# Two-block network: attention, gated feed-forward, convolution, retention and gated recurrence layers

A Trainium2 kernel in Tile, and a series of changes to it. Each change is traced through the code, then its result is given.

The kernel keeps eight activation tiles of 128 × 512 in SBUF and runs two layers of attention with a gated feed-forward part, then two layers that mix convolution, retention and a gated recurrence. The products with weights split each fp32 operand into a float32r high part and a remainder, and `mm3` adds three passes in PSUM; `pair` forms two feed-forward products from seven half-size ones. A `Recorder` collects every operation with its dependencies, `order` simulates the engines and the slots of the lanes "raw", "whi", "wlo", "m", "s" and "p", and `issue` emits the operations in that order. Weights arrive by DMA on the sync queue, ScalarE, VectorE and GpSimd split and combine them, and TensorE multiplies. The tile framework sets the semaphores and gives each lane's tiles their slots.

## The inputs

The reference program's inputs, by name, type and shape:

~~~text
x: float32 [1, 512, 1024]
positions: int32 [512]
attn_norm_g: float32 [2, 1024]
w_in: float32 [2, 1024, 4352]
q_norm_a: float32 [2, 64]
k_norm_a: float32 [2, 64]
sink_a: float32 [2, 8]
q_norm_b: float32 [2, 64]
k_norm_b: float32 [2, 64]
rel_bias_b: float32 [2, 8, 15, 31]
w_proj_a: float32 [2, 512, 1024]
w_proj_b: float32 [2, 512, 1024]
w_out: float32 [2, 1024, 1024]
ffn_norm_g: float32 [2, 1024]
w_gate: float32 [2, 1024, 2816]
w_up: float32 [2, 1024, 2816]
w_down: float32 [2, 2816, 1024]
c_2: float32 [1, 1024]
positions_2: int32 [1, 512]
w_ada_2: float32 [2, 1024, 6144]
b_ada_2: float32 [2, 6144]
w_in_2: float32 [2, 1024, 8192]
ret_norm_g_2: float32 [2, 512]
hgrn_lb_logits_2: float32 [2, 512]
hgrn_norm_g_2: float32 [2, 512]
conv_w_2: float32 [2, 31, 512]
conv_b_2: float32 [2, 512]
conv_ln_g_2: float32 [2, 512]
conv_ln_b_2: float32 [2, 512]
w_branch_2: float32 [2, 3, 512, 1024]
w_out_2: float32 [2, 1024, 1024]
ln1_g_2: float32 [2, 1024]
ln1_b_2: float32 [2, 1024]
ffn_w_up_2: float32 [2, 1024, 5632]
ffn_conv_w_2: float32 [2, 3, 5632]
ffn_conv_b_2: float32 [2, 5632]
ffn_w_down_2: float32 [2, 2816, 1024]
ln2_g_2: float32 [2, 1024]
ln2_b_2: float32 [2, 1024]
~~~

## The kernel

This version passes the check below. Parts that the changes do not touch are left out, as marked.

~~~python
import heapq
from itertools import islice
from contextlib import ExitStack
import numpy as np
import concourse.bass as bass
from concourse import mybir
F32 = mybir.dt.float32
F32R = mybir.dt.float32r
I32 = mybir.dt.int32
U8 = mybir.dt.uint8
AF = mybir.ActivationFunctionType
ALU = mybir.AluOpType
AX = mybir.AxisListType
PSUM = bass.MemoryType.PSUM
P = 128
S = 512
NT = S // P
D = 1024
KD = D // P
DEPTH = 2
EPS = 1e-6
NEG = -1e30
HD = 64
FF1 = 2816
KF = FF1 // P
RH = 4
LEVELS = (1, 2, 4, 8, 16)
CK = 31
ALPHA = (2.0 * DEPTH) ** 0.25
LN_EPS = 1e-5
TWO_PI_PARTS = (6.28125, 0.0019340515136718750, 1.2554228305816650e-06, 2.8571762179e-11)
# ... lines 32 to 43 left out
def _pairs(u):
    return np.concatenate([u[0::2], u[1::2]], 2)
def _col(v):
    return v.reshape(-1, P).T
def _bc(v):
    return np.broadcast_to(v.reshape(1, -1), (P, v.size))
def _tiles(n, lo=0):
    return [np.arange(lo + i * P, lo + (i + 1) * P) for i in range(n)]
def _a_heads():
    return np.concatenate([np.arange(h * HD, (h + 1) * HD) for g in range(4) for h in (g, 4 + g)])
# ... lines 54 to 86 left out
CHUNK_DECAY = [float((1.0 - 2.0 ** (-5.0 - h)) ** P) for h in range(RH)]
# ... lines 88 to 94 left out
def _prepare(inp):
# ... lines 96 to 101 left out
    for l in range(DEPTH):
# ... lines 103 to 117 left out
        o[f"vec{l}"] = np.concatenate([
# ... lines 119 to 121 left out
            np.tile(a["q_norm_b"][l], 2)[:, None], np.tile(a["k_norm_b"][l], 2)[:, None],
# ... lines 123 to 156 left out
LANES = {"raw": (1024, 4), "whi": (1024, 4), "wlo": (1024, 4), "m": (512, 72), "s": (32, 24), "p": (512, 8)}
WINDOW = 3000
HOP = {"PE": 0.21, "ACT": 0.14, "DVE": 0.13, "POOL": 0.1, "SP": 0.05}
TO = {"PE": 0.06, "ACT": 0.0, "DVE": 0.0, "POOL": 0.11, "SP": 0.05}
ACCUM = 0.1
SLOT = 0.25
LOAD = 0.1113
SAME = 0.12
ADA_LATE = 300
DMA_RATE = 340e3
TAPS = 3
SPARE = 0.3
EARLY = 80
TICK = 3.4133
CUT_O, CUT_D, CUT_N = 4, 1, 4
LEAD = 5
CHUNKS = ((0, 8), (8, 15), (15, 22))
class VTile:
    def __init__(self, lane, shape, dtype, name):
        self.lane, self.shape, self.dtype, self.name = lane, shape, dtype, name
        self.real = None
        self.users = []
        self.writers, self.readers = [], []
        self.left = 0
        self.busy = 0.0
class View:
    def __init__(self, tile, ap, steps=()):
        self.tile, self.ap, self.steps = tile, ap, steps
    def _step(self, f):
        return View(self.tile, f(self.ap), self.steps + (f,))
    def __getitem__(self, i):
        return self._step(lambda a: a[i])
    def rearrange(self, pattern, **kw):
        return self._step(lambda a: a.rearrange(pattern, **kw))
    def bitcast(self, dt):
        return self._step(lambda a: a.bitcast(dt))
    def to_broadcast(self, shape):
        return self._step(lambda a: a.to_broadcast(shape))
# ... lines 195 to 201 left out
    def shape(self):
        return self.ap.shape
    @property
    def size(self):
        return self.ap.free_size()
# ... lines 207 to 213 left out
def _meet(a, b):
    return a[0] < b[1] and b[0] < a[1] and a[2] < b[3] and b[2] < a[3]
def _inside(a, b):
    return b[0] <= a[0] and a[1] <= b[1] and b[2] <= a[2] and a[3] <= b[3]
def _cost(eng, name, args, kw):
    if name == "group":
        return kw["cost"]
    out = kw["out"] if "out" in kw else args[0]
    n = out.size
    if eng == "PE":
        if name == "transpose":
            return LOAD
        cols = args[1].size
        if args[2].ap.dtype == F32R:
            return max(n / 2400 + 0.0134, LOAD)
        return 2 * max(2 * n / 2400 + 0.002, LOAD * cols / P)
    views = [v for v in list(args) + list(kw.values()) if isinstance(v, View)]
    ps = any(v.tile.lane == "p" for v in views)
    aps = sum(isinstance(kw.get(k), View) for k in ("scale", "bias", "scalar", "scalar1", "scalar2"))
    if eng == "ACT":
        return (0.051 if ps else 0.1) + 0.093 * aps + n * 0.000833 + (0.1 if "accum_out" in kw else 0)
    if eng == "POOL":
        return 0.15 + n * 0.004
    if eng == "DVE":
        if name in ("tensor_reduce", "bn_stats"):
            n = kw["in_"].size
        one = name in ("tensor_scalar", "tensor_copy", "memset")
        return 0.069 + 0.06 * aps + n * (0.00052 if one and not ps else 0.00104) + (0.01 if "accum_out" in kw else 0)
    return 0.05
class Engine:
    def __init__(self, rec, ways):
        self.rec, self.ways = rec, ways
# ... lines 246 to 249 left out
SETS = {"Exp": {"exp"}, "Tanh": {"exp", "silu", "sigmoid"}, "Silu": {"silu"}, "Sigmoid": {"sigmoid"},
        "Sin": {"silu"}}
class Recorder:
    def __init__(self, scratch):
        self.scratch, self.stand_ins, self.ops, self.tiles = scratch, {}, [], []
        self.tensor = Engine(self, ("PE",))
        self.vector = Engine(self, ("DVE",))
        self.scalar = Engine(self, ("ACT",))
        self.gpsimd = Engine(self, ("POOL",))
        self.sync = Engine(self, ("SP",))
        self.late = 0
        self.urgent = False
    def tile(self, shape, dtype=F32, lane="m", name="t"):
        key = (tuple(shape), dtype)
        if key not in self.stand_ins:
            self.stand_ins[key] = self.scratch.dram_tensor(f"v{len(self.stand_ins)}", tuple(shape), dtype,
                                                           kind="Internal").ap()
        t = VTile(lane, list(shape), dtype, name)
        self.tiles.append(t)
        return View(t, self.stand_ins[key])
    def add(self, ways, name, args, kw):
# ... lines 271 to 283 left out
        elif name == "any_copy":
            op.ways = [("ACT", "copy", kw), ("DVE", "tensor_copy", kw)]
        elif name == "any_affine":
            op.ways = [("ACT", "activation", dict(out=kw["out"], in_=kw["in_"], func=AF.Identity,
                                                  scale=kw["scale"], bias=kw["bias"])),
                       ("DVE", "tensor_scalar", dict(out=kw["out"], in0=kw["in_"], scalar1=kw["scale"],
                                                     scalar2=kw["bias"], op0=ALU.mult, op1=ALU.add))]
        else:
            op.ways = [(w, name, kw) for w in ways]
        op.ways = [(w, m, _cost(w, m, args, k), k) for w, m, k in op.ways]
        al = {id(v.tile): v.tile for v in views}
        ins = [v for k, v in kw.items() if isinstance(v, View) and k not in ("out", "accum_out")]
        if name == "group":
            ins = [v for a in args for v in a[1:3]]
        else:
            ins += [v for v in (args if "out" in kw else args[1:]) if isinstance(v, View)]
        if name == "copy_predicated":
            ins += outs
        preds = {}
        for v in ins:
# ... lines 304 to 316 left out
        for v in ins:
            v.tile.readers.append((v.box(), op))
        for t in al.values():
            t.users.append(op)
            t.left += 1
        preds.pop(op, None)
        if ways == ("PE",):
            op.rows = (args[0] if name == "group" else args)[1].shape[0]
            if name == "group":
                op.columns = sum(a[0].size * (1 if a[2].ap.dtype == F32R else 4) for a in args) / 2
            else:
                op.columns = outs[0].size * (2 if name == "transpose" else 1 if args[2].ap.dtype == F32R else 4)
        op.tiles = list(al.values())
        op.npred, op.succ, op.ready, op.done = len(preds), [], 0.0, False
        for p, data in preds.items():
            p.succ.append((op, data))
        self.ops.append(op)
        return op
    def order(self):
        ops = self.ops
# ... lines 337 to 393 left out
        while n_sched < len(ops):
# ... lines 395 to 411 left out
            while avail[e]:
# ... lines 413 to 417 left out
                other = [w for w in op.ways if w[0] != e]
                if other and max(free[other[0][0]], now) + other[0][2] < now + way[2]:
                    heapq.heappush(future[e], (max(free[other[0][0]], now + 0.05), pr, i))
                    continue
                if not op.urgent:
                    while soon[e] and ops[soon[e][0][1]].done:
                        heapq.heappop(soon[e])
                    if soon[e] and now < soon[e][0][0] < now + way[2] - SPARE:
                        heapq.heappush(future[e], (soon[e][0][0], pr, i))
                        continue
                wait, hold = now, None
                held = []
                for t in op.tiles:
                    if t.real is not None or t.lane not in LANES:
                        continue
                    sl = slots[t.lane]
                    k = sum(x.lane == t.lane for x in held)
                    if len(sl) <= k or not safe(t):
                        hold = t.lane
                        break
                    wait = max(wait, heapq.nsmallest(k + 1, sl)[k] if k else sl[0])
                    held.append(t)
                    live[t.lane].add(t)
                for t in held:
                    live[t.lane].discard(t)
                if hold is not None:
                    heapq.heappush(parked[hold], (pr, i))
                    continue
                if wait > now + 1e-9:
                    heapq.heappush(future[e], (wait, pr, i))
                    continue
                picked = (op, way)
                break
            if picked is None:
                continue
            op, (_, name, cost, kw) = picked
            op.done = True
            for t in op.tiles:
                if t.real is None and t.lane in LANES:
                    heapq.heappop(slots[t.lane])
                    live[t.lane].add(t)
                    t.real = True
            start = op.start = now; op.cost = cost
            if e == "SP":
                free[e] = start + 0.06
                nb = max(v.size for v in list(op.args) + list(op.kw.values()) if isinstance(v, View)) * 4 * P
                dma[0] = max(dma[0], start) + nb / DMA_RATE
                fin = dma[0] + 2.5
# ... lines 466 to 511 left out
    def issue(self, tc, order):
        nc = tc.nc
        engs = {"PE": nc.tensor, "ACT": nc.scalar, "DVE": nc.vector, "POOL": nc.gpsimd, "SP": nc.sync}
        with ExitStack() as ctx:
            pools = {}
            for n, (_, cap) in LANES.items():
                pools[n] = ctx.enter_context(tc.tile_pool(
                    name=n, bufs=cap, **({"space": PSUM} if n == "p" else {})))
            fixed = ctx.enter_context(tc.tile_pool(name="fixed", bufs=1))
# ... lines 521 to 523 left out
            with tc.manual_schedule():
                for op, e, name, kw in order:
                    for t in op.tiles:
                        if t.real is None:
# ... lines 528 to 530 left out
                            else:
                                t.real = fixed.tile(t.shape, t.dtype, name=f"{t.name}_{count}")
# ... lines 533 to 538 left out
    def slot(self, pool, t, count):
        width = LANES[t.lane][0]
        a = pool.tile([P, width], t.dtype, tag=t.lane, name=f"{t.name}_{count}")
# ... lines 542 to 548 left out
class Net:
    def __init__(self, rec, d, out):
        self.r, self.d, self.out = rec, d, out
        self.bg = iter(())
        self.bg_n = 1
        self.raws, self.ready = [], []
    def m(self, dtype=F32, name="m"):
        return self.r.tile([P, S], dtype, "m", name)
    def s(self, shape, name="s"):
        return self.r.tile(shape, F32, "s", name)
    def ps(self, shape=(P, S), name="ps"):
        return self.r.tile(list(shape), F32, "p", name)
    def const(self, shape, dtype=F32, name="c"):
        return self.r.tile(shape, dtype, "c", name)
    def fetch(self, src, width=1024):
        raw = self.r.tile([P, width], F32, "raw", "raw")
        self.r.sync.dma_start(out=raw, in_=src)
        return raw
    def wunit(self, src, width=1024):
        r = self.r
        raw = self.raws.pop(0) if self.raws else self.fetch(src, width)
        hi = r.tile([P, width], F32R, "whi", "whi")
        lo = r.tile([P, width], F32R, "wlo", "wlo")
# ... lines 572 to 578 left out
    def weight_hi(self, src):
        raw = self.fetch(src)
        hi = self.r.tile([P, 1024], F32R, "whi", "whi")
        self.r.scalar.copy(hi, raw)
        return raw, hi
    def weight_lo(self, unit):
        raw, hi = unit
        lo = self.r.tile([P, 1024], F32R, "wlo", "wlo")
        self.r.vector.any_tt(out=lo, in0=raw, in1=hi.bitcast(F32), op=ALU.subtract)
        return raw, hi, lo
    def mm3(self, out, ahi, alo, bhi, blo, start, stop):
        mm = self.r.tensor.matmul
        mm(out, ahi, bhi, start=start, stop=False)
        mm(out, ahi, blo, start=False, stop=False)
        mm(out, alo, bhi, start=False, stop=stop)
    def side(self, groups, cost):
        self.r.tensor.group(*[m for ms in zip(*groups) for m in ms], cost=cost)
    def mm3s(self, out, ahi, alo, bhi, blo):
        return [(out, ahi, bhi, True, False), (out, ahi, blo, False, False), (out, alo, bhi, False, True)]
    def proj_a(self, ps, unit, kts, ops, start=True, stop=True, off=0, sl=slice(0, S)):
        hi, lo = unit
        n = len(kts)
# ... lines 601 to 604 left out
    def proj(self, dram, ops):
        if self.ready:
            return self.ready.pop(0)
        ps = self.ps()
        self.proj_a(ps, self.wunit(dram), range(KD), ops)
        return ps
# ... lines 611 to 636 left out
    def split(self, hi, lo, src, scale=1.0):
        r = self.r
        r.scalar.activation(out=hi, in_=src, func=AF.Copy, scale=scale)
        if isinstance(scale, float) and scale == 1.0:
            r.vector.any_tt(out=lo, in0=src, in1=hi.bitcast(F32), op=ALU.subtract)
        else:
            r.vector.scalar_tensor_tensor(out=lo, in0=src, scalar=scale, in1=hi.bitcast(F32),
                                          op0=ALU.mult, op1=ALU.subtract)
    def parts(self, src, scale=1.0):
        hi, lo = self.m(F32R, "hi"), self.m(F32R, "lo")
        self.split(hi, lo, src, scale)
        return hi, lo
    def spread(self, r):
        n = r.shape[1]
        pb = self.ps([P, n * P])
        for t in range(n):
            self.r.tensor.matmul(pb[:, t * P:(t + 1) * P], r[:, t:t + 1].to_broadcast([P, P]),
                                 self.ident, start=True, stop=True)
        b = self.r.tile([P, n * P], F32, "m", "spread")
        self.r.vector.any_copy(b, pb)
        return b
    def setup(self, first):
        r, d = self.r, self.d
        self.vec = [self.const([P, V_W], name=f"vec{l}") for l in range(DEPTH)]
        r.sync.dma_start(out=self.vec[0], in_=d["vec0"])
        self.x = [self.m(name=f"x{k}") for k in range(KD)]
        first = list(first)
        for k in range(KD):
            r.sync.dma_start(out=self.x[k], in_=d["x"][:, k, :])
            if k % 2 and first:
                self.raws.append(self.fetch(first.pop(0)))
        self.ident = self.const([P, P], name="ident")
        r.sync.dma_start(out=self.ident, in_=d["ident"])
        self.c = self.const([P, C_W], name="cst")
        r.sync.dma_start(out=self.c, in_=d["cst"])
        for l in range(1, DEPTH):
            r.sync.dma_start(out=self.vec[l], in_=d[f"vec{l}"])
        self.ones = self.const([P, 1], name="ones")
        r.vector.memset(self.ones, 1.0)
    def sincos(self, pos_dram, inv, half, name):
        v = self.r.vector
        n = [P, NT, half]
        pi = self.const([P, NT], I32, name + "p")
        self.r.sync.dma_start(out=pi, in_=pos_dram)
        pf = self.const([P, NT], name=name + "f")
        v.tensor_copy(pf, pi)
        cos = self.const(n, name=name + "c")
        sin = self.const(n, name=name + "s")
        ang, kq = [self.r.tile(n, F32, "m", nm) for nm in ("ang", "kq")]
        v.tensor_tensor(out=ang, in0=pf[:, :, None].to_broadcast(n),
                        in1=inv[:, None, :].to_broadcast(n), op=ALU.mult)
        magic = 12582912.0
        for dst, quarter in ((sin, 0.0), (cos, 0.25)):
            v.tensor_scalar(out=kq, in0=ang, scalar1=float(1.0 / (2.0 * np.pi)), scalar2=quarter,
                            op0=ALU.mult, op1=ALU.add)
            v.tensor_scalar(out=kq, in0=kq, scalar1=magic, scalar2=None, op0=ALU.add)
            v.tensor_scalar(out=kq, in0=kq, scalar1=-magic, scalar2=None, op0=ALU.add)
            src = ang
            for part in TWO_PI_PARTS:
                v.scalar_tensor_tensor(out=dst, in0=kq, scalar=-part, in1=src, op0=ALU.mult, op1=ALU.add)
                src = dst
            if quarter:
                v.tensor_scalar(out=dst, in0=dst, scalar1=float(np.pi / 2), scalar2=None, op0=ALU.add)
            v.tensor_scalar(out=dst, in0=dst, scalar1=3.1415925, scalar2=-3.1415925,
                            op0=ALU.min, op1=ALU.max)
            self.r.scalar.activation(out=dst, in_=dst, func=AF.Sin)
        return cos, sin
    def rms(self, gcol):
        r = self.r
        acc = self.m(name="acc")
        hh = [self.parts(self.x[k], gcol[:, k:k + 1]) for k in range(KD)]
        self.hh = [[h[i] for h in hh] for i in range(2)]
        for k in range(KD):
            sq = acc if k == 0 else self.m(name="sq")
            r.scalar.activation(out=sq, in_=self.x[k], func=AF.Square)
            if k:
                r.vector.any_tt(out=acc, in0=acc, in1=sq, op=ALU.add)
        pt = self.ps([P, NT])
        for t in range(NT):
            r.tensor.matmul(pt[:, t:t + 1], acc[:, t * P:(t + 1) * P], self.ones, start=True, stop=True)
        ms = self.s([P, NT], "ms")
        r.vector.tensor_scalar(out=ms, in0=pt, scalar1=1.0 / D, scalar2=EPS, op0=ALU.mult, op1=ALU.add)
        rs = self.s([P, NT], "r")
        self.rsqrt(rs, ms, [P, NT])
        ep = self.s([P, NT], "ep")
        r.vector.tensor_scalar(out=ep, in0=ms, scalar1=EPS, scalar2=None, op0=ALU.mult)
        return rs, self.spread(rs), ep
    def head_rs(self, ps, nh, ep):
        r = self.r
        ss = self.s([P, NT, nh], "ss")
        for t in range(NT):
            sq = self.r.tile([P, nh * HD], F32, "m", "sq")
# ... lines 729 to 737 left out
    def rope_tab(self, g):
        cos, sin = self.cs1
        both = self.r.tile([P, 2, NT, HD], F32, "m", "rt")
# ... lines 741 to 748 left out
    def rope64(self, z, tab, t, nh):
# ... lines 750 to 752 left out
        ta, tb, q = [r.tile(n, F32, "m", nm) for nm in ("ta", "tb", "qr")]
# ... lines 754 to 771 left out
    def attn_a(self, l, rs, ep):
        r, d = self.r, self.d
        vec = self.vec[l]
        ps = self.proj_b(d[f"wqa{l}"], 512, self.hh)
        if l == 0:
            self.cs1 = self.sincos(d["pos"], self.c[:, C_I32:C_I32 + 32], 32, "r1")
        tq = self.rope_tab(vec[:, V_QA:V_QA + HD])
        tk = self.rope_tab(vec[:, V_KA:V_KA + HD])
        rsq = self.head_rs(ps, 8, ep)
        qr = [self.rope64(ps[t], tq, t, 8).rearrange("p h d -> p (h d)") for t in range(NT)]
        qT = [self.transposed(qr, g) for g in range(4)]
        rsg = self.s([P, NT, 8], "rsg")
        r.vector.tensor_scalar(out=rsg.rearrange("p t (k g) -> p t g k", k=2),
                               in0=rsq.rearrange("p t (g k) -> p t g k", k=2), scalar1=0.125,
                               scalar2=None, op0=ALU.mult)
        ps = self.proj_b(d[f"wka{l}"], 256, self.hh)
        rsk = self.head_rs(ps, 2, ep)
        va = r.tile([P, NT, P], F32, "m", "va")
        kr = []
        for t in range(NT):
            k3 = self.rope64(ps[t][:, :P], tk, t, 2)
            r.vector.any_tt(out=k3, in0=k3, in1=rsk[:, t, :, None].to_broadcast([P, 2, HD]), op=ALU.mult)
            kr.append(k3.rearrange("p h d -> p (h d)"))
            r.scalar.activation(out=va[:, t, :], in_=ps[t][:, P:2 * P], func=AF.Copy, scale=rs[:, t:t + 1])
        kT = self.transposed(kr, 0)
        oa = [[self.m(F32R, "oa") for _ in range(4)] for _ in range(2)]
        for t in range(NT):
            self.attn_a_block(l, t, qT, kT, va, rsg, oa)
        return oa
    def attn_a_block(self, l, t, qT, kT, va, rsq, oa):
# ... lines 802 to 810 left out
        for g in range(4):
# ... lines 812 to 815 left out
            for kv in range(2):
                sc[kv][g] = r.tile([P, nk], F32, "m", "sc")
# ... lines 818 to 850 left out
        for g in range(4):
            c = slice(t * P, (t + 1) * P)
            self.split(oa[0][g][:, c], oa[1][g][:, c], o[:, g * P:(g + 1) * P])
    def qk_b(self, w, js, sc, ep):
        r = self.r
        ps = self.proj_b(w, 512, self.hh)
# ... lines 857 to 864 left out
        return [self.transposed(zs, g, sc, js) for g in range(4)]
    def attn_b(self, l, rb, ep):
        r, d = self.r, self.d
        vec = self.vec[l]
# ... lines 869 to 889 left out
    def attn_b_block(self, l, jb, qT, kT, vA, ob):
# ... lines 891 to 896 left out
        for j in range(4):
# ... lines 898 to 900 left out
            sc = r.tile([P, 2, 256], F32, "m", "scb")
# ... lines 902 to 928 left out
        for j in range(4):
            hi, lo = [ob[i][j].rearrange("p (r c) -> p r c", r=8)[:, :, c0:c0 + 16] for i in range(2)]
            self.split(hi, lo, o[:, j * P:(j + 1) * P].rearrange("p (r c) -> p r c", r=8))
    def gated(self, wg, rb, pu, off, ops):
        r = self.r
        ps = self.proj(wg, self.hh)
        g = self.m(name="g")
        if rb is None:
            r.scalar.activation(out=g, in_=ps, func=AF.Tanh, scale=0.5)
        else:
            r.vector.tensor_tensor(out=g, in0=ps, in1=rb, op=ALU.mult)
            r.scalar.activation(out=g, in_=g, func=AF.Tanh, scale=0.5)
        ps = self.ps()
        self.proj_a(ps, pu, range(4), ops, off=off)
        r.vector.scalar_tensor_tensor(out=g, in0=g, scalar=1.0, in1=ps, op0=ALU.add, op1=ALU.mult)
        return g
    def block1_layer(self, l):
        vec = self.vec[l]
        rs, rb, ep = self.rms(vec[:, V_G1:V_G1 + KD])
        oa = self.attn_a(l, rs, ep)
        if l == 0:
            self.tables()
        ob = self.attn_b(l, rb, ep)
        self.mix1(l, rb, oa, ob)
        rs, rb, ep = self.rms(vec[:, V_G2:V_G2 + KD])
        self.ffn1(l, rb)
    def mix1(self, l, rb, oa, ob):
        r, d = self.r, self.d
        ya = []
        for m in range(KD):
            if m % 2 == 0:
                pu = self.wunit(d[f"wpa{l}"][m // 2])
            ya.append(self.gated(d[f"wga{l}"][m], rb, pu, 4 * (m % 2), oa))
        mix = []
        for m in range(KD):
            if m % 2 == 0:
                pu = self.wunit(d[f"wpb{l}"][m // 2])
            yb = self.gated(d[f"wgb{l}"][m], rb, pu, 4 * (m % 2), ob)
            r.vector.any_tt(out=yb, in0=ya[m], in1=yb, op=ALU.add)
            mix.append(self.parts(yb, 0.5))
        mix = [[a[i] for a in mix] for i in range(2)]
        for m in range(KD):
            ps = self.proj(d[f"wo{l}"][m], mix)
            r.vector.tensor_tensor(out=self.x[m], in0=ps, in1=self.x[m], op=ALU.add)
    def forms(self, gcol, rb):
        v = self.r.vector
        h0, h1 = slice(0, S // 2), slice(S // 2, S)
        b = []
        for k in range(KD):
            t = self.m(name="b")
            v.scalar_tensor_tensor(out=t, in0=self.x[k], scalar=gcol[:, k:k + 1], in1=rb,
                                   op0=ALU.mult, op1=ALU.mult)
            b.append(t)
        f = {n: [] for n in ("b11", "b21", "b22", "t1", "t2", "t3", "t4")}
        def take(a, *names):
            hi, lo = self.parts(a)
            for n, h in zip(names, (h0, h1)):
                if n:
                    f[n].append((hi[:, h], lo[:, h]))
        for k in range(KD // 2):
            u, w = b[k], b[k + KD // 2]
            ta, tb = self.m(name="ta"), self.m(name="tb")
            take(u, "b11", None)
            take(w, "b21", "b22")
            v.any_tt(out=ta[:, h0], in0=u[:, h1], in1=u[:, h0], op=ALU.subtract)
            v.any_tt(out=tb[:, h0], in0=w[:, h1], in1=u[:, h1], op=ALU.subtract)
            v.any_tt(out=ta[:, h1], in0=w[:, h1], in1=ta[:, h0], op=ALU.subtract)
            v.any_tt(out=tb[:, h1], in0=w[:, h0], in1=ta[:, h1], op=ALU.subtract)
            take(tb, "t3", "t4")
            take(ta, "t1", "t2")
        return f
    def pair(self, da, db, f, outs):
        r = self.r
        v = r.vector
        h0, h1 = slice(0, S), slice(S, 2 * S)
        ra, rb = self.fetch(da), self.fetch(db)
        sums = [self.m(name="ws") for _ in range(4)]
        r.late -= EARLY
        sub = r.gpsimd.tensor_tensor
        sub(out=sums[0], in0=rb[:, h0], in1=rb[:, h1], op=ALU.add)
        sub(out=sums[1], in0=sums[0], in1=ra[:, h0], op=ALU.subtract)
        v.any_tt(out=sums[2], in0=ra[:, h0], in1=rb[:, h0], op=ALU.subtract)
        sub(out=sums[3], in0=ra[:, h1], in1=sums[1], op=ALU.subtract)
        whole = [r.tile([P, 1024], F32R, n, n) for n in ("whi", "wlo")]
        self.split(*whole, ra)
        w = {"a11": [a[:, h0] for a in whole], "a12": [a[:, h1] for a in whole]}
        for i in (0, 2):
            two = [r.tile([P, 1024], F32R, n, n) for n in ("whi", "wlo")]
            for j, h in ((1, h1), (0, h0)) if i == 0 else ((0, h0), (1, h1)):
                w[f"s{i + j + 1}"] = [a[:, h] for a in two]
                self.split(*w[f"s{i + j + 1}"], sums[i + j])
        w["a22"] = self.parts(rb[:, h1])
        r.late += EARLY
        half = lambda n: r.tile([P, S // 2], F32, "m", n)
        def mul(a, b):
            out = self.ps([P, S // 2], "pq")
            for k in range(KD // 2):
                c = slice(k * P, (k + 1) * P)
                self.mm3(out, w[a][0][:, c], w[a][1][:, c], *f[b][k], k == 0, k == KD // 2 - 1)
            return out
        def plus(out, a, b):
            v.tensor_tensor(out=out, in0=a, in1=b, op=ALU.add)
            return out
        p1 = half("p1")
        r.scalar.copy(p1, mul("a11", "b11"))
        u2 = plus(half("u2"), mul("s2", "t2"), p1)
        u3 = plus(half("u3"), mul("s3", "t3"), u2)
        p5 = mul("s1", "t1")
        plus(outs[3], p5, u3)
        plus(u2, p5, u2)
        plus(outs[0], mul("a12", "b21"), p1)
        plus(outs[1], mul("s4", "b22"), u2)
        plus(outs[2], mul("a22", "t4"), u3)
    def ffn1(self, l, rb):
        r, d = self.r, self.d
        v = r.vector
        h0, h1 = slice(0, S // 2), slice(S // 2, S)
        f = None
        for lo, hi in CHUNKS:
            uu = []
            for m in range(lo, hi):
                g, t = self.m(name="g"), self.m(name="t")
                if m < LEAD:
                    ps = self.proj(d[f"wg{l}"][m], self.hh)
                    v.tensor_tensor(out=g, in0=ps, in1=rb, op=ALU.mult)
                    r.scalar.activation(out=g, in_=g, func=AF.Silu)
                    ps = self.proj(d[f"wu{l}"][m], self.hh)
                    v.tensor_tensor(out=t, in0=ps, in1=rb, op=ALU.mult)
                else:
                    if f is None:
                        f = self.forms(self.vec[l][:, V_G2:V_G2 + KD], rb)
                    self.pair(d[f"wg{l}"][m], d[f"wu{l}"][m], f, (g[:, h0], g[:, h1], t[:, h0], t[:, h1]))
                    r.scalar.activation(out=g, in_=g, func=AF.Silu)
                v.any_tt(out=g, in0=g, in1=t, op=ALU.mult)
                uu.append(self.parts(g))
            uu = [[a[i] for a in uu] for i in range(2)]
            for m in range(KD):
                ps = self.ps()
                self.proj_a(ps, self.wunit(d[f"wd{l}"][m][:, lo * P:hi * P], (hi - lo) * P), range(hi - lo), uu)
                v.tensor_tensor(out=self.x[m], in0=ps, in1=self.x[m], op=ALU.add)
    def product(self, units, ops):
        ps = self.ps()
        for u, w, ks in units:
            self.proj_a(ps, self.wunit(u, w), ks, ops, start=ks[0] == 0, stop=u is units[-1][0])
        return ps
    def down_units(self, dram):
        return [(dram[:, a * P:(a + n) * P], n * P, range(a, a + n)) for a, n in ((0, 8), (8, 8), (16, 6))]
    def setup2(self):
# ... lines 1077 to 1084 left out
        raw = r.tile([P, len(LEVELS), P // 2], I32, "m", "levi")
# ... lines 1086 to 1108 left out
        for l in range(DEPTH):
# ... lines 1110 to 1112 left out
            else:
                v.tensor_copy(cum, sm[:, 0])
            v.tensor_tensor(out=self.lb[:, l, 0], in0=cum, in1=sm[:, 0], op=ALU.subtract)
            v.tensor_scalar(out=self.lb[:, l, 1], in0=self.lb[:, l, 0], scalar1=-1.0, scalar2=1.0,
                            op0=ALU.mult, op1=ALU.add)
        self.mod = [self.const([P, 2, 48], name=f"mod{l}") for l in range(DEPTH)]
        self.aff = [self.const([P, 6, KD], name=f"aff{l}") for l in range(DEPTH)]
        self.bg = self.ada_pieces()
    def ada_pieces(self):
        for l in range(DEPTH):
            for n in range(48):
                yield lambda l=l, n=n: self.ada(l, n)
    def ada(self, l, n):
        r = self.r
        late, r.late = r.late, r.late + ADA_LATE
        w = self.fetch(self.d[f"wada{l}"][n])
        for i in range(2):
            x = w[:, i * S:(i + 1) * S]
            r.vector.tensor_tensor_reduce(out=x, in0=x, in1=self.cond[i], scale=1.0, scalar=0.0,
                                          op0=ALU.mult, op1=ALU.add, accum_out=self.mod[l][:, i, n:n + 1])
        r.late = late
    def affine(self, l):
        v = self.r.vector
        z, f = self.vez[l], self.aff[l]
        m = self.mod[l][:, 0]
        v.tensor_tensor(out=m, in0=m, in1=self.mod[l][:, 1], op=ALU.add)
        v.tensor_tensor(out=m, in0=m, in1=z[:, Z_BA:Z_BA + 48], op=ALU.add)
        sh1, sc1, sh2, sc2 = m[:, 0:8], m[:, 8:16], m[:, 24:32], m[:, 32:40]
        v.tensor_scalar(out=f[:, 0], in0=sc1, scalar1=1.0, scalar2=None, op0=ALU.add)
        v.tensor_copy(f[:, 1], sh1)
        v.scalar_tensor_tensor(out=f[:, 2], in0=sc2, scalar=1.0, in1=z[:, Z_G1:Z_G1 + 8], op0=ALU.add, op1=ALU.mult)
        v.scalar_tensor_tensor(out=f[:, 3], in0=sc2, scalar=1.0, in1=z[:, Z_B1:Z_B1 + 8], op0=ALU.add, op1=ALU.mult)
        v.tensor_tensor(out=f[:, 3], in0=f[:, 3], in1=sh2, op=ALU.add)
        if l:
            y = self.vez[l - 1]
            v.scalar_tensor_tensor(out=f[:, 4], in0=sc1, scalar=1.0, in1=y[:, Z_G2:Z_G2 + 8], op0=ALU.add, op1=ALU.mult)
            v.scalar_tensor_tensor(out=f[:, 5], in0=sc1, scalar=1.0, in1=y[:, Z_B2:Z_B2 + 8], op0=ALU.add, op1=ALU.mult)
            v.tensor_tensor(out=f[:, 5], in0=f[:, 5], in1=sh1, op=ALU.add)
    def to_h(self, src, scale, shift, k):
# ... lines 1152 to 1154 left out
        return self.parts(t)
    def ln_start(self, st, v):
        r = self.r
        ps = self.ps()
# ... lines 1159 to 1164 left out
    def ln_add(self, st, w, sl=slice(0, S)):
        r = self.r
        sq = r.tile([P, sl.stop - sl.start], F32, "m", "lsq")
        r.scalar.activation(out=sq, in_=w, func=AF.Square)
        for n, a in (("s", w), ("q", sq)):
            r.vector.any_tt(out=st[n][:, sl], in0=st[n][:, sl], in1=a, op=ALU.add)
    def ln_stats(self, st, n, sl=slice(0, S)):
        r = self.r
        v = r.vector
        toks = range(sl.start // P, sl.stop // P)
        k = len(toks)
        r.urgent = k < NT
        ps = self.ps([P, 2, k])
        for i, a in enumerate((st["s"], st["q"])):
            for j, t in enumerate(toks):
                r.tensor.matmul(ps[:, i, j:j + 1], a[:, t * P:(t + 1) * P], self.ones, start=True, stop=True)
        m, q, t, rr = [self.s([P, k], nm) for nm in ("lnm", "lnv", "lnt", "lnr")]
        v.tensor_scalar(out=m, in0=ps[:, 0], scalar1=1.0 / n, scalar2=None, op0=ALU.mult)
        v.tensor_scalar(out=q, in0=ps[:, 1], scalar1=1.0 / n, scalar2=LN_EPS, op0=ALU.mult, op1=ALU.add)
        mb = self.spread(m)
        v.tensor_tensor(out=t, in0=m, in1=m, op=ALU.mult)
        v.tensor_tensor(out=q, in0=q, in1=t, op=ALU.subtract)
        self.rsqrt(rr, q, [P, k])
        rb = self.spread(rr)
        r.urgent = False
        return mb, rb
    def conv31(self, l):
        r, d = self.r, self.d
        z = self.vez[l]
        us = []
        for c in range(4):
            pb = self.proj(d[f"wcb{l}"][c], self.hh)
            pa = self.proj(d[f"wca{l}"][c], self.hh)
            u = self.m(name="cu")
            r.scalar.activation(out=u, in_=pb, func=AF.Tanh, scale=0.5)
            r.vector.scalar_tensor_tensor(out=u, in0=u, scalar=1.0, in1=pa, op0=ALU.add, op1=ALU.mult)
            us.append(u)
        accs, st = [], {}
        self.bg, self.bg_n = self.conv31_taps(z, us, accs, st), TAPS
        return accs, st
    def conv31_taps(self, z, us, accs, st):
        v = self.r.vector
        w = lambda c, j: z[:, Z_CW + c * CK + j:Z_CW + c * CK + j + 1]
        def tap(c, j):
            if j == 0:
                acc = self.m(name="cacc")
                accs.append(acc)
                self.r.scalar.activation(out=acc, in_=us[c], func=AF.Identity, scale=w(c, CK - 1),
                                         bias=z[:, Z_CB + c:Z_CB + c + 1])
            else:
                acc = accs[c]
                v.scalar_tensor_tensor(out=acc[:, j:], in0=us[c][:, :S - j], scalar=w(c, CK - 1 - j),
                                       in1=acc[:, j:], op0=ALU.mult, op1=ALU.add)
            if j == CK - 1:
                if c:
                    v.any_tt(out=acc, in0=acc, in1=st["c"], op=ALU.subtract)
                    self.ln_add(st, acc)
                else:
                    self.ln_start(st, acc)
        for c in (0, 2):
            for j in range(CK):
                yield lambda c=c, j=j: tap(c, j)
                yield lambda c=c, j=j: tap(c + 1, j)
    def conv31_end(self, l, accs, st):
        r, z = self.r, self.vez[l]
        for f in self.bg:
            f()
        mb, rb = self.ln_stats(st, 4 * P)
        for a in accs:
            r.vector.any_tt(out=a, in0=a, in1=mb, op=ALU.subtract)
        uc = []
        for c in range(4):
            a = accs[c]
            r.vector.any_tt(out=a, in0=a, in1=rb, op=ALU.mult)
            r.scalar.activation(out=a, in_=a, func=AF.Silu, scale=z[:, Z_CG + c:Z_CG + c + 1],
                                bias=z[:, Z_CL + c:Z_CL + c + 1])
            uc.append(self.parts(a))
        return [[a[i] for a in uc] for i in range(2)]
# ... lines 1243 to 1248 left out
    def rope128(self, z, t):
# ... lines 1250 to 1253 left out
        ta, tb, q = [r.tile(n, F32, "m", nm) for nm in ("ra", "rb", "rr")]
# ... lines 1255 to 1259 left out
        return q.rearrange("p h d -> p (h d)")
    def values(self, dram):
        ps = self.proj_b(dram, 512, self.hh)
        out = []
        for t in range(NT):
            v = self.m(name="val")
            self.r.vector.any_copy(v, ps[t])
            out.append(v)
        return out
    def finish(self, o, mean, rs, sg):
        r = self.r
        y = r.tile([P, NT, P], F32, "m", "fin")
# ... lines 1272 to 1282 left out
    def retention(self, l):
        r, d = self.r, self.d
        T = []
        for n, sc in (("rq", 1.0), ("rk", float(P) ** -0.5)):
            ps = self.proj_b(d[f"w{n}{l}"], 512, self.hh)
            zs = [self.rope128(ps[t], t) for t in range(NT)]
            if n == "rq":
                both = self.fetch(d["dec"])
                dec, past = [both[:, i * S:(i + 1) * S] for i in range(2)]
                qd = [r.tile([P, NT - 1, P], F32, "m", "qd") for _ in range(RH)]
# ... lines 1293 to 1306 left out
        for h in range(RH):
# ... lines 1308 to 1313 left out
            w = r.tile([P, NT, P], F32, "m", "rw")
# ... lines 1315 to 1318 left out
            state = r.tile([P, NT - 1, P], F32, "m", "rst")
# ... lines 1320 to 1340 left out
    def hgrn(self, l):
        val = self.values(self.d[f"wgi{l}"])
        u = [self.hgrn_head(l, h, val) for h in range(RH)]
        return [[a[i] for a in u] for i in range(2)]
    def hgrn_head(self, l, h, val):
# ... lines 1346 to 1356 left out
        w = [r.tile([P, NT, P], F32, "m", "hw"), r.tile([P, NT, P], F32, "m", "hx"),
             r.tile([P, 2, P], F32, "m", "hy")]
# ... lines 1359 to 1383 left out
        def decayed(h):
            qp = r.tile([P, S // 2], F32, "m", "qp")
# ... lines 1386 to 1395 left out
        while True:
# ... lines 1397 to 1418 left out
            tot = r.tile([P, n], F32, "m", "tot")
# ... lines 1420 to 1429 left out
        for t in range(NT):
            sq = r.tile([P, P], F32, "m", "hsq")
            r.scalar.activation(out=sq, in_=o[:, t], func=AF.Square, accum_out=ss[:, t:t + 1])
        v.tensor_scalar(out=ss, in0=ss, scalar1=1.0 / P, scalar2=LN_EPS, op0=ALU.mult, op1=ALU.add)
        rr = self.s([P, NT], "hr")
        self.rsqrt(rr, ss, [P, NT])
        sg = self.silu_gain(d[f"wgg{l}"], self.vez[l][:, Z_HG:Z_HG + 4], h)
        return self.finish(o, None, rr, sg)
    def mixer2(self, l):
        r, d = self.r, self.d
        accs, st = self.conv31(l)
        u = [self.retention(l), self.hgrn(l), None]
        y = []
        for b in range(3):
            if b == 2:
                u[2] = self.conv31_end(l, accs, st)
            for m in range(KD):
                if m % 2 == 0:
                    pu = self.wunit(d[f"wbr{l}"][b, m // 2])
                g = self.gated(d[f"wgt{l}"][b, m], None, pu, 4 * (m % 2), u[b])
                if b == 0:
                    y.append(g)
                else:
                    r.vector.any_tt(out=y[m], in0=g, in1=y[m], op=ALU.add)
        mix = [self.parts(y[m], 0.5) for m in range(KD)]
        mix = [[a[i] for a in mix] for i in range(2)]
        z, f = self.vez[l], self.aff[l]
        self.out_ln(lambda m: [(d[f"wo2{l}"][m], 1024, range(KD))], CUT_O, mix, self.mod[l][:, 0, 16:24],
                    f[:, 2], f[:, 3], z[:, Z_G1:Z_G1 + 8], z[:, Z_B1:Z_B1 + 8],
                    [d[f"wup{l}"][m] for m in (0, KF, 1, KF + 1)[:CUT_N]])
    def out_ln(self, units, n_cut, ops, gate, hs, hb, g, b, nxt):
        r = self.r
        st = {}
        halves = (slice(0, S // 2), slice(S // 2, S))
        def residual(m, ps, sl):
# ... lines 1465 to 1497 left out
        for i, ((mb, rb), sl) in enumerate(zip(norms, halves)):
            for m in range(KD):
# ... lines 1500 to 1506 left out
                t = r.tile([P, S // 2], F32, "m", "ht")
# ... lines 1508 to 1561 left out
    def block2(self, layers):
        f = self.aff[0]
        hh = [self.to_h(self.x[k], f[:, 0], f[:, 1], k) for k in range(KD)]
        self.hh = [[a[i] for a in hh] for i in range(2)]
        for l in range(layers):
            self.mixer2(l)
            self.ffn2(l)
    def run(self, layers1=DEPTH, layers2=DEPTH):
        d = self.d
        self.setup(d["wqa0"][u] for u in range(3))
        def tables():
            if layers2:
                self.cs2 = self.sincos(d["pos2"], self.c[:, C_I64:C_I64 + 64], 64, "r2")
                self.setup2()
        self.tables = tables
        for l in range(layers1):
            self.block1_layer(l)
        if layers2:
            for f in self.bg:
                f()
            for l in range(DEPTH):
                self.affine(l)
            self.block2(layers2)
        if layers2 < DEPTH:
            for k in range(KD):
                self.r.sync.dma_start(out=self.out[:, k, :], in_=self.x[k])
def tile_net(tc, d, out, **kw):
    import concourse.bacc as bacc
    rec = Recorder(bacc.Bacc("TRN2", target_bir_lowering=False, num_devices=1))
    Net(rec, d, out).run(**kw)
    rec.issue(tc, rec.order())
    return rec
def kernel(**inputs):
# ... lines 1595 to 1599 left out
    d = {k[3:]: nc.dram_tensor(k, v.shape, mybir.dt.from_np(v.dtype), kind="ExternalInput").ap()
         for k, v in arrays.items()}
    out = nc.dram_tensor("out_0", (P, KD, S), F32, kind="ExternalOutput").ap()
# ... lines 1603 to 1608 left out
~~~

## The check

Each version is built for the chip and then run in the instruction-level simulator with its race detector on. The run must end, and the outputs must be finite and agree with the reference within bounds. A version can fail by a data race (a PSUM bank conflict among them), a semaphore race, a deadlock, NaN or inf, wrong values, a read of memory that it has not written, or a refusal by the build. The simulator fills memory that was never written with NaN and refuses most reads of bytes that still belong to an earlier tile. Tile gives a tile its slot at its first write; tiles of one tag take their slots in the order in which the code first writes them, while other ready work may be reordered; a deadlock over slots is found when the kernel is built.

## Change 1, to the kernel above

~~~diff
--- before.py
+++ after.py
@@ -169,7 +169,7 @@
 EARLY = 80
 TICK = 3.4133
 CUT_O, CUT_D, CUT_N = 4, 1, 4
-LEAD = 5
+LEAD = 2
 CHUNKS = ((0, 8), (8, 15), (15, 22))
 class VTile:
     def __init__(self, lane, shape, dtype, name):
@@ -233,7 +233,7 @@
     if eng == "ACT":
         return (0.051 if ps else 0.1) + 0.093 * aps + n * 0.000833 + (0.1 if "accum_out" in kw else 0)
     if eng == "POOL":
-        return 0.15 + n * 0.004
+        return 0.15 + n * 0.0029
     if eng == "DVE":
         if name in ("tensor_reduce", "bn_stats"):
             n = kw["in_"].size
@@ -1007,7 +1007,7 @@
         sub = r.gpsimd.tensor_tensor
         sub(out=sums[0], in0=rb[:, h0], in1=rb[:, h1], op=ALU.add)
         sub(out=sums[1], in0=sums[0], in1=ra[:, h0], op=ALU.subtract)
-        v.any_tt(out=sums[2], in0=ra[:, h0], in1=rb[:, h0], op=ALU.subtract)
+        sub(out=sums[2], in0=ra[:, h0], in1=rb[:, h0], op=ALU.subtract)
         sub(out=sums[3], in0=ra[:, h1], in1=sums[1], op=ALU.subtract)
         whole = [r.tile([P, 1024], F32R, n, n) for n in ("whi", "wlo")]
         self.split(*whole, ra)
~~~

The change lowers LEAD from 5 to 2, so pair handles more of ffn1's columns, reduces the modelled POOL cost, and computes sums[2] on gpsimd rather than through any_tt. Two things are to be checked: whether the "m" and "raw" lanes have slots for every tile live once forms runs at m == 2, and whether sums[2] is complete before split reads it.

`forms` runs four values of k with four `take` calls each, and every call makes a hi and a lo tile: 32 "m" tiles. At m == 2 they join 8 x tiles and 4 tiles of `uu`, while the eight `b` tiles go as k advances, fewer than 50 in all; `hh` has its last reader at m = 1. The fullest point of the chunk is m = 7 in layer 0: x 8, `cond` 2, forms 32, `uu` 14, g and t 2, `sums` 4, the parts of a22 2, and p1, u2, u3 make 67 of 72. A pair holds `ra` and `rb`, 2 of 4 "raw" slots, and `order` parks an op when `len(sl) <= k`.

`sums[2]` is written whole by `sub` from `ra[:, h0]` and `rb[:, h0]`. Its readers are the two ops of `split` at i = 2, j = 0, recorded later, so a read-after-write wait stands between the engines. All operands are SBUF tiles over the same 128 partitions. The Trainium skill, "GPSIMD Engine Reference", bars that engine from PSUM, and none of these operands lies there. The subtraction is unchanged, and 0.0029 enters only `_cost`.

Verdict: it passes the check.

Result: the version passed the check.

## Change 2, to the kernel above

~~~diff
--- before.py
+++ after.py
@@ -1,5 +1,5 @@
 import heapq
-from itertools import islice
+from itertools import chain, islice
 from contextlib import ExitStack
 import numpy as np
 import concourse.bass as bass
@@ -168,6 +168,7 @@
 SPARE = 0.3
 EARLY = 80
 TICK = 3.4133
+WARM = 7
 CUT_O, CUT_D, CUT_N = 4, 1, 4
 LEAD = 5
 CHUNKS = ((0, 8), (8, 15), (15, 22))
@@ -657,13 +658,21 @@
         return b
     def setup(self, first):
         r, d = self.r, self.d
+        self.ones = self.const([P, 1], name="ones")
+        r.vector.memset(self.ones, 1.0)
+        r.scalar.activation(out=self.s([P, 1], "warm"), in_=self.ones, func=AF.Square)
+        w = r.tile([P, S // 2], F32, "m", "warm")
+        r.vector.memset(w, 1.0)
+        ps = self.ps([P, S // 2], "warm")
+        for _ in range(WARM):
+            r.tensor.matmul(ps, w[:, :P], w, start=True, stop=True)
         self.vec = [self.const([P, V_W], name=f"vec{l}") for l in range(DEPTH)]
         r.sync.dma_start(out=self.vec[0], in_=d["vec0"])
         self.x = [self.m(name=f"x{k}") for k in range(KD)]
         first = list(first)
         for k in range(KD):
             r.sync.dma_start(out=self.x[k], in_=d["x"][:, k, :])
-            if k % 2 and first:
+            if k in (0, 3, 5):
                 self.raws.append(self.fetch(first.pop(0)))
         self.ident = self.const([P, P], name="ident")
         r.sync.dma_start(out=self.ident, in_=d["ident"])
@@ -671,8 +680,6 @@
         r.sync.dma_start(out=self.c, in_=d["cst"])
         for l in range(1, DEPTH):
             r.sync.dma_start(out=self.vec[l], in_=d[f"vec{l}"])
-        self.ones = self.const([P, 1], name="ones")
-        r.vector.memset(self.ones, 1.0)
     def sincos(self, pos_dram, inv, half, name):
         v = self.r.vector
         n = [P, NT, half]
@@ -701,16 +708,18 @@
                             op0=ALU.min, op1=ALU.max)
             self.r.scalar.activation(out=dst, in_=dst, func=AF.Sin)
         return cos, sin
-    def rms(self, gcol):
+    def rms(self, gcol, late=0):
         r = self.r
         acc = self.m(name="acc")
         hh = [self.parts(self.x[k], gcol[:, k:k + 1]) for k in range(KD)]
         self.hh = [[h[i] for h in hh] for i in range(2)]
+        r.late += late
         for k in range(KD):
             sq = acc if k == 0 else self.m(name="sq")
             r.scalar.activation(out=sq, in_=self.x[k], func=AF.Square)
             if k:
                 r.vector.any_tt(out=acc, in0=acc, in1=sq, op=ALU.add)
+        r.late -= late
         pt = self.ps([P, NT])
         for t in range(NT):
             r.tensor.matmul(pt[:, t:t + 1], acc[:, t * P:(t + 1) * P], self.ones, start=True, stop=True)
@@ -944,7 +953,7 @@
         return g
     def block1_layer(self, l):
         vec = self.vec[l]
-        rs, rb, ep = self.rms(vec[:, V_G1:V_G1 + KD])
+        rs, rb, ep = self.rms(vec[:, V_G1:V_G1 + KD], 0 if l else 150)
         oa = self.attn_a(l, rs, ep)
         if l == 0:
             self.tables()
@@ -954,6 +963,7 @@
         self.ffn1(l, rb)
     def mix1(self, l, rb, oa, ob):
         r, d = self.r, self.d
+        self.bg, self.bg_n = self.pieces[0], 1
         ya = []
         for m in range(KD):
             if m % 2 == 0:
@@ -970,6 +980,7 @@
         for m in range(KD):
             ps = self.proj(d[f"wo{l}"][m], mix)
             r.vector.tensor_tensor(out=self.x[m], in0=ps, in1=self.x[m], op=ALU.add)
+        self.bg = iter(())
     def forms(self, gcol, rb):
         v = self.r.vector
         h0, h1 = slice(0, S // 2), slice(S // 2, S)
@@ -1117,11 +1128,10 @@
                             op0=ALU.mult, op1=ALU.add)
         self.mod = [self.const([P, 2, 48], name=f"mod{l}") for l in range(DEPTH)]
         self.aff = [self.const([P, 6, KD], name=f"aff{l}") for l in range(DEPTH)]
-        self.bg = self.ada_pieces()
-    def ada_pieces(self):
-        for l in range(DEPTH):
-            for n in range(48):
-                yield lambda l=l, n=n: self.ada(l, n)
+        self.pieces = [self.ada_pieces(l) for l in range(DEPTH)]
+    def ada_pieces(self, l):
+        for n in range(48):
+            yield lambda n=n: self.ada(l, n)
     def ada(self, l, n):
         r = self.r
         late, r.late = r.late, r.late + ADA_LATE
@@ -1200,7 +1210,8 @@
             r.vector.scalar_tensor_tensor(out=u, in0=u, scalar=1.0, in1=pa, op0=ALU.add, op1=ALU.mult)
             us.append(u)
         accs, st = [], {}
-        self.bg, self.bg_n = self.conv31_taps(z, us, accs, st), TAPS
+        self.taps = self.conv31_taps(z, us, accs, st)
+        self.bg, self.bg_n = self.taps, TAPS
         return accs, st
     def conv31_taps(self, z, us, accs, st):
         v = self.r.vector
@@ -1227,7 +1238,7 @@
                 yield lambda c=c, j=j: tap(c + 1, j)
     def conv31_end(self, l, accs, st):
         r, z = self.r, self.vez[l]
-        for f in self.bg:
+        for f in self.taps:
             f()
         mb, rb = self.ln_stats(st, 4 * P)
         for a in accs:
~~~

The change adds warm-up work to setup, delays the first rms squares, splits ada_pieces by layer, and runs pieces[0] as background work in mix1. Two things are to be checked: whether the warm-up tiles are written before any read and give back their slots, and whether every piece of pieces[0] and pieces[1] has run before affine reads mod[l].

`self.ones` and `w` each get a memset before their readers, the Square activation and the 7 matmuls. The activation's "s" tile and the PSUM tile are only written, and every matmul has `start=True` on the same 256 columns. No later op names the three lane tiles, so one slot each of "s", "m" and "p" comes back.

`self.pieces` is a new name and holds two generators of 48 callables. It is indexed only in mix1, `self.bg, self.bg_n = self.pieces[0], 1`, for l = 0 and l = 1 alike. mix1 ends with `self.bg = iter(())`, so `for f in self.bg:` in run walks an empty iterator. However many of `pieces[0]` have been drawn, `pieces[1]` is never advanced.

mod[1] gets its first values only from `accum_out=self.mod[l][:, i, n:n + 1]` in ada with l = 1, which is called zero times. Yet affine at l = 1 begins with `v.tensor_tensor(out=m, in0=m, in1=self.mod[l][:, 1], op=ALU.add)`, a read of all 96 unwritten columns. No op writes those columns before this read.

Verdict: it reads memory that it has not written, or goes out of bounds.

Result: the version read memory that it had not written, or went out of bounds.

~~~text
RuntimeError: Attempt to read data for sbuf tensor mod1_2206_10763 (id: 1673) accessed memory that's uninitialized
~~~

## Change 3, on top of change 1

~~~diff
--- before.py
+++ after.py
@@ -291,6 +291,7 @@
         else:
             op.ways = [(w, name, kw) for w in ways]
         op.ways = [(w, m, _cost(w, m, args, k), k) for w, m, k in op.ways]
+        wr = {id(v.tile): v.tile for v in outs}
         al = {id(v.tile): v.tile for v in views}
         ins = [v for k, v in kw.items() if isinstance(v, View) and k not in ("out", "accum_out")]
         if name == "group":
@@ -327,6 +328,7 @@
             else:
                 op.columns = outs[0].size * (2 if name == "transpose" else 1 if args[2].ap.dtype == F32R else 4)
         op.tiles = list(al.values())
+        op.new = [t for t in wr.values() if len(t.users) == 1 and t.lane in LANES]
         op.npred, op.succ, op.ready, op.done = len(preds), [], 0.0, False
         for p, data in preds.items():
             p.succ.append((op, data))
@@ -427,8 +429,8 @@
                         continue
                 wait, hold = now, None
                 held = []
-                for t in op.tiles:
-                    if t.real is not None or t.lane not in LANES:
+                for t in op.new:
+                    if t.real is not None:
                         continue
                     sl = slots[t.lane]
                     k = sum(x.lane == t.lane for x in held)
@@ -452,8 +454,8 @@
                 continue
             op, (_, name, cost, kw) = picked
             op.done = True
-            for t in op.tiles:
-                if t.real is None and t.lane in LANES:
+            for t in op.new:
+                if t.real is None:
                     heapq.heappop(slots[t.lane])
                     live[t.lane].add(t)
                     t.real = True
@@ -997,7 +999,7 @@
             take(tb, "t3", "t4")
             take(ta, "t1", "t2")
         return f
-    def pair(self, da, db, f, outs):
+    def pair(self, da, db, f):
         r = self.r
         v = r.vector
         h0, h1 = slice(0, S), slice(S, 2 * S)
@@ -1019,26 +1021,29 @@
                 self.split(*w[f"s{i + j + 1}"], sums[i + j])
         w["a22"] = self.parts(rb[:, h1])
         r.late += EARLY
-        half = lambda n: r.tile([P, S // 2], F32, "m", n)
-        def mul(a, b):
-            out = self.ps([P, S // 2], "pq")
+        ps = [self.ps([P, S // 2], "pq") for _ in range(4)]
+        def mul(out, a, b, start, stop):
             for k in range(KD // 2):
                 c = slice(k * P, (k + 1) * P)
-                self.mm3(out, w[a][0][:, c], w[a][1][:, c], *f[b][k], k == 0, k == KD // 2 - 1)
-            return out
-        def plus(out, a, b):
-            v.tensor_tensor(out=out, in0=a, in1=b, op=ALU.add)
-            return out
+                self.mm3(out, w[a][0][:, c], w[a][1][:, c], *f[b][k], start and k == 0, stop and k == KD // 2 - 1)
+        half = lambda n: r.tile([P, S // 2], F32, "m", n)
+        mul(ps[0], "a11", "b11", True, True)
         p1 = half("p1")
-        r.scalar.copy(p1, mul("a11", "b11"))
-        u2 = plus(half("u2"), mul("s2", "t2"), p1)
-        u3 = plus(half("u3"), mul("s3", "t3"), u2)
-        p5 = mul("s1", "t1")
-        plus(outs[3], p5, u3)
-        plus(u2, p5, u2)
-        plus(outs[0], mul("a12", "b21"), p1)
-        plus(outs[1], mul("s4", "b22"), u2)
-        plus(outs[2], mul("a22", "t4"), u3)
+        r.scalar.copy(p1, ps[0])
+        mul(ps[1], "s2", "t2", True, True)
+        u2 = half("u2")
+        v.tensor_tensor(out=u2, in0=ps[1], in1=p1, op=ALU.add)
+        mul(ps[2], "s3", "t3", True, True)
+        u3 = half("u3")
+        v.tensor_tensor(out=u3, in0=ps[2], in1=u2, op=ALU.add)
+        mul(ps[3], "s1", "t1", True, True)
+        yield ps[3], u3
+        mul(ps[0], "a12", "b21", False, True)
+        yield ps[0], None
+        mul(ps[3], "s4", "b22", False, True)
+        yield ps[3], u2
+        mul(ps[2], "a22", "t4", False, True)
+        yield ps[2], u2
     def ffn1(self, l, rb):
         r, d = self.r, self.d
         v = r.vector
@@ -1057,8 +1062,14 @@
                 else:
                     if f is None:
                         f = self.forms(self.vec[l][:, V_G2:V_G2 + KD], rb)
-                    self.pair(d[f"wg{l}"][m], d[f"wu{l}"][m], f, (g[:, h0], g[:, h1], t[:, h0], t[:, h1]))
-                    r.scalar.activation(out=g, in_=g, func=AF.Silu)
+                    outs = (t[:, h1], g[:, h0], g[:, h1], t[:, h0])
+                    for o, (ps, a) in zip(outs, self.pair(d[f"wg{l}"][m], d[f"wu{l}"][m], f)):
+                        if a is None:
+                            r.scalar.activation(out=o, in_=ps, func=AF.Silu)
+                            continue
+                        v.tensor_tensor(out=o, in0=ps, in1=a, op=ALU.add)
+                        if o is outs[2]:
+                            r.scalar.activation(out=o, in_=o, func=AF.Silu)
                 v.any_tt(out=g, in0=g, in1=t, op=ALU.mult)
                 uu.append(self.parts(g))
             uu = [[a[i] for a in uu] for i in range(2)]
~~~

The change has order reserve slots only through op.new, and turns pair into a generator that accumulates second products onto PSUM tiles already read. Two things are to be checked: whether each tile's first recorded writer, which op.new selects, is also its first scheduled writer, and whether ps[0], ps[2] and ps[3] still hold the intended partial sums when mul continues with start False.

`op.new` keeps a tile only at its first recorded user. For i == 0, pair records the halves of `two` as `((1, h1), (0, h0))`, so the copy of `sums[1]` carries the reservation and that of `sums[0]` none. `sums[1]` reads `sums[0]` and is at least one POOL operation later, 1.63 µs in the model, so the s1 copy is ready first and goes without a look at `slots`.

Each "p" tile is a whole 2 KiB bank in which only its own matmuls change written bits, so ps[0], ps[2] and ps[3] keep their sums.

A pair takes three of four "whi" slots. While s1 is uncharged, `order` counts one too few, and a fifth tile meets its first write, an activation, with four held. `issue` emits the operations inside `tc.manual_schedule()`, so ScalarE keeps them in that order. Behind it stand copies the holders need: `two` is freed after matmuls on both halves, `whole` after a12, which must follow `r.scalar.copy(p1, ps[0])`. No holder leaves, so the activation never starts. Raw tiles wait for ACT copies behind it, so all four "raw" slots stay held and the next fetch stalls.

Verdict: it deadlocks.

Result: the version deadlocked.

~~~text
DeadlockException: Deadlock detected!
Tile whi_821_3834 (needed by I-3835, InstActivation from kernel.py::540) is waiting for a slot of tag 'whi' of pool 'whi' (bufs=4); all of that tag's slots are held by whi_785_3667, whi_793_3710, whi_801_3755, whi_819_3823.
Tile raw_906_4144 (needed by I-4145, InstDMACopy from kernel.py::540) is waiting for a slot of tag 'raw' of pool 'raw' (bufs=4); all of that tag's slots are held by raw_810_3798, raw_823_3845, raw_825_3851, raw_832_3882.
If the tiles on a line above must be live at the same time, raise bufs= for their tag or give some of them another tag.
  line 1614, in kernel: with tile.TileContext(nc) as tc:
~~~
